# A change to a kernel

A Trainium2 kernel in raw Bass. Each change is traced through the code before it is run; then its result is given, and at the end why.

## The inputs

From the reference program:

~~~python
D_MODEL = 1024
BATCH = 1
SEQ = 512
DEPTH = 2
A_HEADS = 8
A_HEAD_DIM = 64
IDX_HEADS = 8
IDX_DIM = 64
TOPK_MAX = 256
B_HEADS = 8
Q_RANK = 256
KV_RANK = 128
NOPE_DIM = 64
ROPE_DIM = 32
V_DIM = 64
ROPE_THETA = 10000.0
NUM_BUCKETS = 32
MAX_DISTANCE = 128
D_FF = 2816
CONV_WIDTH = 3
Q_BLOCK = 128
LN_EPS = 1e-5
RMS_EPS = 1e-6
DEEPNORM_ALPHA = (2 * DEPTH) ** 0.25
DEEPNORM_BETA = (8 * DEPTH) ** -0.25
A_WIDTH = A_HEADS * A_HEAD_DIM
B_WIDTH = B_HEADS * V_DIM
SPLIT_SIZES = (A_WIDTH, A_WIDTH, A_WIDTH, IDX_HEADS * IDX_DIM, IDX_DIM, IDX_HEADS,
               Q_RANK, KV_RANK, ROPE_DIM, D_MODEL, D_MODEL)
IN_WIDTH = sum(SPLIT_SIZES)
CHUNK = 64
N_A_LAYERS = DEPTH // 2
N_B_LAYERS = DEPTH - N_A_LAYERS
RET_HEADS = 8
RET_QK_DIM = D_MODEL // RET_HEADS
RET_V_DIM = 2 * RET_QK_DIM
RET_QK_WIDTH = RET_HEADS * RET_QK_DIM
RET_WIDTH = RET_HEADS * RET_V_DIM
RET_IN_WIDTH = 2 * RET_QK_WIDTH + 2 * RET_WIDTH
DIFF_HEADS = 8
DIFF_V_DIM = 2 * DIFF_HEAD_DIM
EPS = 1e-6
def setup_inputs(seed=0):
    out = dict(first_inputs(seed))
    for name, value in second_inputs(seed + 1).items():
        if name != "x":
            out[name + "_2"] = value
    return out
def setup_inputs(seed=0):
    import zlib
    import numpy as np
    out = dict(_drawn_inputs(seed))
    spreads = {}
    factors = {'rel_bias': 8.0,
     'b_ada': 4.835,
     'q_norm_g': 8.0,
     'kv_norm_g': 8.0,
     'conv_b': 8.0,
     'kv_norm_2': 3.154,
     'lam_q2_2': 25.488,
     'lam_k2_2': 200.0,
     'sub_norm_b_2': 119.314,
     'lam_k1_2': 4.104}
    for name, (base, spread) in spreads.items():
        noise = np.random.default_rng([zlib.crc32(name.encode()), seed]).standard_normal(out[name].shape)
        drawn = base * np.exp(spread * noise) if base else spread * noise
        out[name] = jnp.asarray(drawn.astype(out[name].dtype))
    for name, factor in factors.items():
        out[name] = (out[name] * factor).astype(out[name].dtype)
    return out
~~~

## The kernel

This version passes the check below. Parts that the changes do not touch are left out, as marked.

~~~python
import math
from contextlib import ExitStack
import numpy as np
import concourse.bass as bass
from concourse import mybir
fp32 = mybir.dt.float32
fp32r = mybir.dt.float32r
bf16 = mybir.dt.bfloat16
i32 = mybir.dt.int32
ALU = mybir.AluOpType
ACT = mybir.ActivationFunctionType
P = 128
D = 1024
S = 512
DEPTH = 2
KD = D // P
NB = S // P
H = 8
HD = 64
# ... lines 20 to 29 left out
SLOT = 2048
GSLOT = 11 * P
KB = 1024
# ... lines 33 to 44 left out
C_ID, C_ONE, C_MEAN, C_TRI, C_INV, C_SGN, C_LNE, C_RMSE, C_SEL, C_HALF, C_HOT, C_THR, NC = (
# ... lines 46 to 83 left out
def build(nc, a):
    ctx = ExitStack()
    with ctx:
        base = -(-nc.sbuf_base // 64) * 64
        def sb(name, shape, at, dt=fp32):
            return nc.alloc_sbuf_tensor_at(name, shape, dt, offset=base + int(at))
        def sem(name):
            return ctx.enter_context(nc.semaphore(name))
# ... lines 92 to 95 left out
        h_hi = sb("h_hi", [P, KD, S], 64 * KB, fp32r)
        h_lo = sb("h_lo", [P, KD, S], 80 * KB, fp32r)
        at = 96 * KB
        fixed = {}
        def keep(name, cols, dt=fp32):
            nonlocal at
            fixed[name] = sb(name, [P, cols], at, dt)
            at += -(-cols * 4 // 32) * 32
# ... lines 104 to 107 left out
        par = [keep(f"par{i}", NP1) for i in range(DEPTH)]
        assert at - par_at >= 4 * S
        par2 = keep("par2", NP2)
        mod = [keep(f"mod{i}", 48) for i in range(DEPTH)]
# ... lines 112 to 114 left out
        esum = keep("esum", 64)
        rsum = keep("rsum", 64)
# ... lines 117 to 123 left out
        ident, ones, mean_w = ck[:, C_ID:C_ID + P], ck[:, C_ONE:C_ONE + P], ck[:, C_MEAN:C_MEAN + P]
# ... lines 125 to 127 left out
        gates_b = sb("gates_b", [P, KD, S], 141 * KB)
# ... lines 129 to 133 left out
        iw_row = sb("iw_row", [H, S], 161 * KB)
        c_hi = sb("c_hi", [P, 3, S], 181 * KB, fp32r)
# ... lines 136 to 146 stand in the diff
        OM = [sb(f"OM{i}", [P, 512], (181 + 2 * i) * KB) for i in range(NB)]
        qa = sb("qa", [P, 4, S], 125 * KB)
# ... lines 149 to 151 left out
        yb_hi = sb("yb_hi", [P, 4, S], 173 * KB, fp32r)
# ... lines 153 to 223 left out
        banks = [ctx.enter_context(nc.psum_tensor(f"bank{i}", [P, 512], fp32)) for i in range(8)]
# ... lines 225 to 233 left out
        tile_evac = sem("tile_evac")
# ... lines 235 to 276 left out
        exp_done = sem("exp_done")
        t_done = sem("t_done")
# ... lines 279 to 285 stand in the diff
        ys_lo = sem("ys_lo")
        q_rope = sem("q_rope")
# ... lines 288 to 370 left out
        units = [(i, h) for i in range(NB) for h in range(H)]
        NU = len(units)
        def aidx(l, kind):
            return 2 * l + 1 - kind
# ... lines 375 to 387 left out
        BESIDE_TILE, BESIDE_LAST = (TILE_GB, TILE_QK, TILE_GA, TILE2_G2), (KD - 1, KD - 1, KD - 1, KD - 1)
# ... lines 389 to 392 left out
        OUT_FIRST = (7, 4)
        OUT_BANKS = (0, 1, 5, 6, 0, 1, 0, 1)
# ... lines 395 to 402 left out
        BIAS_BANKS = (2, 3, 6, 7)
# ... lines 404 to 406 left out
        def _(sp):
# ... lines 408 to 420 left out
            def weights_loop(l, m, count, src, at):
                with sp.Fori(0, count // 2) as it:
                    for s in range(2):
                        sp.wait_ge(w_ready, it * 2 + (slot_no(l, m) + s - 1))
                        cols = src.shape[-1]
# ... lines 426 to 441 left out
            for l in range(DEPTH):
# ... lines 443 to 469 left out
                for u, (i, h) in enumerate(units):
                    U = aidx(l, 0) * NU + u
                    if u < 4:
# ... lines 473 to 475 left out
                        sp.wait_ge(s_done, aidx(l, 0) * NU)
# ... lines 477 to 506 left out
            sp.wait_ge(rest_done, 2 * DEPTH)
            sp.wait_ge(std_done, 2 * DEPTH)
# ... lines 509 to 613 left out
            def chain(ins):
                nonlocal n_pool
                n_pool += 1
                ins.then_inc(pool_c, 1)
                pool.wait_ge(pool_c, n_pool)
# ... lines 619 to 659 left out
        def _(pe):
            def wait_slot(l, m):
                pe.wait_ge(w_ready, slot_no(l, m) + 1)
            def wait_bank(l, t, nbanks=4):
                pe.wait_ge(tile_evac, tdone(l, t - nbanks))
            def mm3(out, w, cols, xh, xl, first, last):
                nc.tensor.matmul(out, w[0][:, cols], xh, start=first, stop=False)
                nc.tensor.matmul(out, w[0][:, cols], xl, start=False, stop=False)
                return nc.tensor.matmul(out, w[1][:, cols], xh, start=False, stop=last)
            def split(l, m):
                r = slot_no(l, m) % 2
                return w_hi[r], w_lo[r]
# ... lines 672 to 676 left out
            def tiles_loop(l, m, t, slots, after_slot=None):
                n = slot_no(l, m)
                with pe.Fori(0, slots // 2) as it:
                    for s in range(2):
                        pe.wait_ge(w_ready, it * 2 + (n + s + 1))
                        for q in range(2):
                            tt = t + 2 * s + q
                            pe.wait_ge(tile_evac, it * 4 + tdone(l, tt - 4))
                            tile(banks[tt % 4][:, :], split(l, m + s), q * D, h_hi, h_lo, KD).then_inc(tile_done, 1)
# ... lines 686 to 706 left out
            def bias_unit(i, G):
                n = (i + 1) * P
                bank = banks[BIAS_BANKS[G % 4]]
# ... lines 710 to 713 left out
                for part in range(3):
                    for g in range(4):
                        ins = nc.tensor.matmul(bank[32 * g:32 * g + 32, 0:n], wb[part][:, min(g, 1), :],
# ... lines 717 to 734 left out
            for i, G in BIAS_UNITS:
# ... lines 736 to 740 left out
                if G in (16, 23, 27):
                    ada_columns((16, 23, 27).index(G))
# ... lines 743 to 748 stand in the diff
                pe.wait_ge(tile_evac, tdone(l, (TILE_VA if kind == 0 else TILE_UV) - 1))
                if kind == 0:
# ... lines 751 to 754 left out
                def head_pair(t):
                    i, h = units[t]
                    n = (i + 1) * P
                    pe.wait_ge(logit, A * NU + t)
                    if t == 0:
                        pe.wait_ge(tile_evac, tdone(l, TILE_VA + 1))
                    for c in range(2):
                        rows = slice(c * HD, (c + 1) * HD)
                        nc.tensor.matmul(banks[4 + c][:, 0:n], q[rows, h // 2, i * P:(i + 1) * P], kk[rows, h // 2, 0:n],
                                         start=True, stop=True).then_inc(s_done, 1)
                def first_branch(k0):
                    if k0 == 0:
# ... lines 767 to 772 stand in the diff
                    if kind == 0 and t == NU + 2:
                        first_branch(0)
                    if kind == 0 and t == NU + 3:
                        first_branch(2).then_inc(tile_done, 1)
                    if t < NU and kind == 1:
                        i, h = units[t]
                        U = A * NU + t
# ... lines 780 to 786 left out
                    if 2 <= t <= NU + 1:
                        u = t - 2
                        i, h = units[u]
                        U = A * NU + u
                        pe.wait_ge(exp_done, U + 1)
                        if U >= 2:
                            pe.wait_ge(pt_evac, U - 1)
# ... lines 794 to 796 left out
                            pe.wait_ge(ada_mod, 3 * l + 2)
                        for b in range(i + 1):
# ... lines 799 to 824 stand in the diff
                        if k == 0:
# ... lines 826 to 833 stand in the diff
            def stat(w, bank, src, f, first=0):
                return nc.tensor.matmul(banks[bank][:, :], w, src, start=(f == first), stop=(f == KD - 1))
            def by_token(bank, src):
                for b in range(NB):
                    ins = nc.tensor.matmul(banks[bank][:, b * P:(b + 1) * P], src[:, b * P:(b + 1) * P], mean_w,
# ... lines 839 to 847 left out
            def norm_stats(l, which, f):
# ... lines 849 to 853 left out
                elif f == 7:
# ... lines 855 to 862 left out
                    for b in range(NB):
                        ins = nc.tensor.matmul(banks[6][:, b * P:(b + 1) * P], ln_tok[:, 8 + b:9 + b].broadcast_to([P, P]),
                                               ident, start=True, stop=True)
                    ins.then_inc(rep_done, 1)
                    keep_warm(0, 5)
            def slot_tiles(l, m, t):
                wait_slot(l, m)
                for q in range(2):
                    wait_bank(l, t + q)
                    tile(banks[(t + q) % 4][:, :], split(l, m), q * D, h_hi, h_lo, KD).then_inc(tile_done, 1)
            def first_slot(l, m, t, xh, xl, high, n_high, low, n_low, nbanks=4):
# ... lines 874 to 877 left out
                for k in range(KD + 1):
                    if k < KD:
                        pe.wait_ge(high, n_high + k + 1)
                        for q in range(2):
                            cols = slice(q * D + k * P, q * D + (k + 1) * P)
# ... lines 883 to 892 left out
            for l in range(DEPTH):
# ... lines 894 to 939 left out
                w = split(l, SLOT_UQ)
                wkv = split(l, SLOT_UKV)
# ... lines 942 to 954 left out
                for m in range(NB):
# ... lines 956 to 959 left out
                    mm3(banks[UV_BANKS[m]][:, :], (c_hi[:, 2, m * P:(m + 1) * P], c_lo[:, 2, m * P:(m + 1) * P]), slice(0, P),
# ... lines 961 to 966 left out
                A = aidx(l, 1)
                pe.wait_ge(logit, NU * (A + 1))
                pe.wait_ge(pt_evac, NU * (A + 1))
                for half in range(2):
# ... lines 971 to 982 stand in the diff
                            ins = mm3(banks[4 + m][:, :], (h_hi[:, kk, m * P:(m + 1) * P], h_lo[:, kk, m * P:(m + 1) * P]),
                                      slice(0, P), w[0][:, k * 512:(k + 1) * 512], w[1][:, k * 512:(k + 1) * 512],
# ... lines 985 to 990 left out
                pe.wait_ge(logit, NU * (aidx(l, 0) + 1))
                pe.wait_ge(pt_evac, NU * (aidx(l, 0) + 1))
                for f in range(1, KD):
# ... lines 994 to 997 left out
                    tile(banks[4 + f % 4][:, :], split(l, SLOT_BR + f // 4), (f % 4) * 512, yb_hi, yb_lo, 4
                         ).then_inc(tile_done, 1)
                for f in range(KD):
# ... lines 1001 to 1006 left out
                    tile(banks[f % 4][:, :], split(l, m), (f % 4) * 512, h_hi, h_lo, 4).then_inc(tile_done, 1)
                first_slot(l, SLOT_OUT, TILE_OUT, m_hi, m_lo, br_hi, KD * l, tile_evac, tdone(l, TILE_BRA) - 1)
                norm_stats(l, 0, 1)
                for f in range(2, KD):
# ... lines 1011 to 1013 left out
                    if f < 7:
                        ins = tile(banks[OUT_BANKS[f]][:, :], split(l, SLOT_OUT + f // 2), (f % 2) * D, m_hi, m_lo, KD)
                    else:
                        tile(banks[1][:, :], split(l, SLOT_OUT + 3), D, m_hi, m_lo, 5, last=False)
# ... lines 1018 to 1044 left out
            def swap_loop(l, m, t, slots, dst, swaps, matrix, which, tables):
# ... lines 1046 to 1052 left out
                def turned(j, it=0):
# ... lines 1054 to 1056 left out
                    tile(banks[j % 4][:, :], split(l, m + j // 2), (j % 2) * D, h_hi, h_lo, KD).then_inc(tile_done, 1)
# ... lines 1058 to 1101 left out
            pe.wait_ge(sq_used, KD * (2 * DEPTH + 1))
# ... lines 1103 to 1161 left out
            def out_a(f, it=0):
                pe.wait_ge(w_ready, it * 2 + (slot_no(2, SLOT2_OUTA + f) + 1))
                pe.wait_ge(tile_evac, it * 2 + tdone(2, TILE2_OUTA + f - 2))
                tile(banks[f % 2][:, :], split(2, SLOT2_OUTA + f % 2), 0, y_hi, y_lo, 16).then_inc(tile_done, 1)
# ... lines 1166 to 1177 left out
            for g in range(2):
                for half in range(2):
                    w = split(2, SLOT2_V2 + 2 * g + half)
                    wait_slot(2, SLOT2_V2 + 2 * g + half)
                    for b in range(NB):
# ... lines 1183 to 1193 left out
                        if b % 2:
                            f = 4 * g + 2 * half + b // 2
                            if f == 0:
                                pe.wait_ge(qk_ready, 2 + 24)
                                pe.wait_ge(x_ready, KD * 2 * DEPTH + 3)
# ... lines 1199 to 1201 left out
                            for c in range(NB):
                                ins = nc.tensor.transpose(banks[4 + f % 2][:, c * P:(c + 1) * P], x[:, f, c * P:(c + 1) * P],
                                                          ident)
                            ins.then_inc(xt_done, 1)
                    if g == 0 and half == 0:
                        pe.wait_ge(sq_used, KD * (2 * DEPTH + 3))
# ... lines 1208 to 1211 left out
            def gate_step(tt, k):
# ... lines 1213 to 1216 left out
                ins = mm3(banks[2 + tt % 2][:, :], split(2, m), slice((tt % 2) * D + k * P, (tt % 2) * D + (k + 1) * P),
                          h_hi[:, k, :], h_lo[:, k, :], k == 0, k == KD - 1)
# ... lines 1219 to 1223 left out
            UB = 2 * DEPTH * NU
            OUT_BANK = (3, 4, 5, 6, 0, 1, 3, 4)
            def out_step(g, k):
# ... lines 1227 to 1229 left out
                    wait_slot(2, SLOT2_OUTB + s)
                    pe.wait_ge(ry_lo, NB * H + 2 * i + k // 4 + 1)
# ... lines 1232 to 1238 stand in the diff
                w = split(2, SLOT2_OUTB + s) if s < 2 else (wo[2 * s - 4], wo[2 * s - 3])
                at = slice((k % 4) * 512, (k % 4) * 512 + 512)
                ins = mm3(banks[OUT_BANK[g]][:, :], (yo_hi[:, k, tokens], yo_lo[:, k, tokens]), slice(0, P),
# ... lines 1242 to 1244 left out
            def out_turn(i, c):
                bank = 7 if i == NB - 1 and c else 2
# ... lines 1247 to 1249 left out
                if bank == 2 and i + c:
                    pe.wait_ge(ry_mul, NB * H + 2 * i + c)
                for j in range(4):
                    ins = nc.tensor.transpose(banks[bank][:, j * P:(j + 1) * P],
                                              O2[i % 2][:, (4 * c + j) * P:(4 * c + j + 1) * P], ident)
                ins.then_inc(yt_done, 1)
            out_steps = [(g, k) for g in range(2 * NB) for k in range(KD)]
            taken = 0
            for t in range(NU + 3):
                if t < NU:
                    i, h = units[t]
                    n = (i + 1) * P
                    for c in range(2):
                        if t:
                            pe.wait_ge(logit, UB + 2 * (t - 1) + c + 1)
                        rows = slice(c * HD, (c + 1) * HD)
                        nc.tensor.matmul(banks[4 + c][:, 0:n], q2[rows, h, i * P:(i + 1) * P], k2[rows, h, 0:n],
                                         start=True, stop=True).then_inc(s_done, 1)
                if 2 <= t <= NU + 1:
                    u = t - 2
                    i, h = units[u]
                    pe.wait_ge(wd_ready, u + 1)
                    if u >= 2:
                        pe.wait_ge(pt_evac, UB + u - 1)
                    for b in range(i + 1):
                        ins = nc.tensor.transpose(banks[6 + u % 2][:, b * P:(b + 1) * P],
                                                  PD[u % 2][:, b * P:(b + 1) * P], ident)
                    ins.then_inc(t_done, 1)
                if 3 <= t <= NU + 2:
                    u = t - 3
# ... lines 1280 to 1286 stand in the diff
                    ins.then_inc(pv_done, 1)
                if t < len(BESIDE[3]):
# ... lines 1289 to 1301 left out
        def _(act):
# ... lines 1303 to 1305 left out
            def chain(ins):
                nonlocal n_act
                n_act += 1
                ins.then_inc(act_c, 1)
                act.wait_ge(act_c, n_act)
            def split_hi(l, m, cols=SLOT):
                n = slot_no(l, m)
                act.wait_ge(w_full[n % 2], 16 * (n // 2 + 1))
                A_(w_hi[n % 2][:, 0:cols], w_raw[n % 2][:, 0:cols], ACT.Copy).then_inc(w_hi_done, 1)
            def split_hi_loop(it, l, m):
                n = slot_no(l, m)
                act.wait_ge(w_full[n % 2], it * 16 + 16 * (n // 2 + 1))
                A_(w_hi[n % 2][:, :], w_raw[n % 2][:, :], ACT.Copy).then_inc(w_hi_done, 1)
            act.wait_ge(loaded, LOADS)
            A_(c_wide[:, :, :], csilu[:, :].rearrange("p (k o) -> p k o", o=1).broadcast_to([P, 8, 32]), ACT.Silu
# ... lines 1321 to 1325 left out
            def make_h(j):
                A_(h_hi[:, j, :], x[:, j, :], ACT.Identity, bias=mod[0][:, j:j + 1], scale=mod[0][:, 8 + j:9 + j]
# ... lines 1328 to 1341 left out
            for i, G in BIAS_UNITS:
# ... lines 1343 to 1345 left out
                if G in (10, 18, 23, 28):
                    half = (10, 18, 23, 28).index(G)
                    act.wait_ge(ada_row, half + 1)
                    A_(ada_rows[half][:, :], banks[4 + half % 2][:, :], ACT.Copy).then_inc(ada_copied, 1)
# ... lines 1350 to 1354 left out
                    for j in range(2):
                        make_h(j)
# ... lines 1357 to 1366 stand in the diff
                    act.wait_ge(q_sum, H * (l + 1))
                def weigh(t):
                    if t < NU:
                        U = Ai * NU + t
                        n = (units[t][0] + 1) * P
                        act.wait_ge(logit, U + 1)
                        A_(L[t % 3][:, 0:n], L[t % 3][:, 0:n], ACT.Exp, bias=nmax[:, t:t + 1], scale=-1.0,
                           accum_out=esum[:, t:t + 1]).then_inc(exp_done, 1)
                for t in range(NU + 8):
                    tt = ended(kind, t - 1)
                    if tt is not None:
                        act.wait_ge(tile_done, tdone(l, BESIDE_TILE[kind] + tt))
                        if kind:
# ... lines 1380 to 1386 stand in the diff
                        u = t - 2
# ... lines 1388 to 1404 stand in the diff
                    A_(ln_tok[:, 12:13], ln_eps, ACT.Sqrt)
                if split_after and f < 7:
# ... lines 1407 to 1416 left out
            def norm_tail(l, which, split_after):
# ... lines 1418 to 1421 left out
                A_(ht[0][:, :], banks[5][:, :], ACT.Copy).then_inc(rest_ready, 1)
                split_hi(l, *split_after)
                act.wait_ge(gb_ready, k + 1)
                for j in range(KD):
                    act.wait_ge(zn_ready, k * KD + j + 1)
                    A_(h_hi[:, j, :], banks[2 + j % 2][:, :], ACT.Identity, bias=ln_gb[:, 8 + j:9 + j]).then_inc(h_hid, 1)
# ... lines 1428 to 1432 left out
            for l in range(DEPTH):
# ... lines 1434 to 1438 left out
                for t in range(8):
                    if t < 4:
                        evac(l, t, iq[:, t, :]).then_inc(tile_evac, 1)
                    elif t == 4:
# ... lines 1443 to 1445 left out
                        A_(ik2[64:128, :], banks[0][0:64, :], ACT.Copy).then_inc(tile_evac, 1)
# ... lines 1447 to 1459 left out
                for u in range(len(PAIRS) + 1):
                    tt = ended(2, u - 1)
                    if u < len(PAIRS):
                        n = (PAIRS[u][0] + 1) * P
                        for c in range(2):
                            s_ = banks[4 + 2 * (u % 2) + c][:, 0:n]
                            act.wait_ge(idx_s, NI * l + 2 * u + c + 1)
                            A_(s_, s_, ACT.Relu, scale=HD ** -0.5).then_inc(idx_relu, 1)
# ... lines 1468 to 1478 left out
                    if u == 7:
                        for j in range(3):
                            act.wait_ge(c_norm, 3 * l + j + 1)
                            A_(c_hi[:, j, :], c_raw[:, j, :], ACT.Copy).then_inc(c_hid, 1)
# ... lines 1483 to 1486 left out
                for pos, (what, j) in enumerate(UPS):
                    b = banks[pos % 4]
                    act.wait_ge(tile_done, tdone(l, TILE_UQ + pos))
                    if what == "q":
                        if j == H - 1:
                            n = slot_no(l, SLOT_QK)
                            act.wait_ge(w_full[n % 2], 16 * (n // 2 + 1))
                            A_(w_hi[n % 2][:, 0:1024], w_raw[n % 2][:, 0:1024], ACT.Copy).then_inc(w_half, 1)
                        act.wait_ge(q_rope, H * l + j + 1)
                        A_(qm[0:64, j, :], b[0:64, :], ACT.Copy).then_inc(tile_evac, 1)
                        if j == H - 1:
                            A_(w_hi[n % 2][:, 1024:SLOT], w_raw[n % 2][:, 1024:SLOT], ACT.Copy).then_inc(w_hi_done, 1)
                    else:
                        if j == 0:
                            act.wait_ge(ada_used, 2 * (12 * l + 9))
                        A_(km[0:64, 2 * j, :], b[0:64, :], ACT.Copy)
                        A_(km[0:64, 2 * j + 1, :], b[64:128, :], ACT.Copy).then_inc(tile_evac, 1)
                A_(ln_tok[:, 13:14], ln_eps, ACT.Exp)
                act.wait_ge(tile_done, tdone(l, TILE_UV + 3))
                split_hi(l, SLOT_UKV + 2)
                softmax(l, 1)
# ... lines 1508 to 1521 stand in the diff
                        A_(h_hi[:, f, :], qa[:, f, :], ACT.Copy).then_inc(ys_hi, 1)
                    if f % 4 == 3:
                        act.wait_ge(tile_done, tdone(l, TILE_BRB + f))
                        split_hi(l, SLOT_BR + f // 4 + 2)
                for f in range(KD + 1):
# ... lines 1527 to 1529 left out
                    if f < KD:
                        act.wait_ge(br_sum, l * KD + f + 1)
                        A_(m_hi[:, f, :], banks[f % 4][:, :], ACT.Copy).then_inc(br_hi, 1)
                        if l == 0:
                            A_(x[:, f, :], x[:, f, :], ACT.Copy, scale=ALPHA).then_inc(x_alpha, 1)
# ... lines 1535 to 1538 left out
                with act.Fori(0, KF // 2) as it:
                    for s in range(2):
# ... lines 1541 to 1555 left out
                        A_(u_hi[:, bass.ds(it * 2 + s, 1), :].rearrange("p o s -> p (o s)"), banks[4 + s][:, :], ACT.Copy
                           ).then_inc(u_hid, 1)
                for f in range(KD):
                    act.wait_ge(half_done, HALVES * l + 2 + f)
                    cols = GSLOT if f < KD - 1 else SLOT
# ... lines 1561 to 1565 left out
            def take_h(chunks):
                for j in chunks:
                    act.wait_ge(h_tmp, j + 1)
                    A_(h_hi[:, j, :], ht[j % 2][:, :], ACT.Copy).then_inc(h_hid, 1)
# ... lines 1570 to 1586 left out
            for g in range(4):
                act.wait_ge(half_done, DEPTH * HALVES + g + 1)
                split_hi(2, SLOT2_V + 2 * g + 2)
                for f in range(4 * g, 4 * g + 4) if g < 2 else ():
                    x_shift(3, (f,))
                    act.wait_ge(x_ready, KD * 3 + f + 1)
                    act.wait_ge(sq_used, KD * 2 * DEPTH + f - 1)
# ... lines 1594 to 1599 left out
            def ret_hi(U):
                h, i = divmod(U, NB)
                act.wait_ge(ry_mul, U + 1)
                A_(y_hi[:, 2 * h:2 * h + 2, i * P:(i + 1) * P], yt[U % 2][:, :, :], ACT.Copy).then_inc(ry_hi, 1)
# ... lines 1604 to 1618 left out
            for f in range(KD):
                act.wait_ge(tile_done, tdone(2, TILE2_OUTA + f))
                act.wait_ge(sq_used, k0 + f - 1)
                bank = banks[OUT_FIRST[f] if f < 2 else f % 2]
                A_(sqp[f % 2][:, :], bank[:, :], ACT.Square, scale=1.0 / 32).then_inc(sq_ready, 1)
                A_(y2[:, f, :], bank[:, :], ACT.Copy).then_inc(tile_evac, 1)
                split_hi(2, SLOT2_OUTA + f + 2)
            for f in range(KD):
                if f < 3:
                    act.wait_ge(x_ready, KD * 2 * DEPTH + f + 1)
# ... lines 1629 to 1634 left out
                A_(h_hi[:, f, :], banks[2 + f % 2][:, :], ACT.Copy).then_inc(h_hid, 1)
            raw_loop(SLOT2_K2, TILE2_K2, 4, k2)
            for f in range(KD):
                act.wait_ge(sq_used, KD * (2 * DEPTH + 2) + f - 1)
# ... lines 1639 to 1643 left out
            for g in range(2):
                xt_copy(4 * g)
                xt_copy(4 * g + 1)
                act.wait_ge(half_done, DEPTH * HALVES + 4 + g + 1)
# ... lines 1648 to 1662 left out
            UB = 2 * DEPTH * NU
# ... lines 1664 to 1669 left out
            def out_hi(i, c):
                act.wait_ge(ry_mul, NB * H + 2 * i + c + 1)
                A_(yo_hi[:, 4 * c:4 * c + 4, i * P:(i + 1) * P],
                   yd[c][:, :].rearrange("p (j q) -> p j q", j=4), ACT.Copy).then_inc(ry_hi, 1)
            for t in range(NU + 4):
# ... lines 1675 to 1680 left out
                if t < NU:
                    n = (units[t][0] + 1) * P
                    for c in range(2):
                        act.wait_ge(logit, UB + 2 * t + c + 1)
                        e = EX[2 * (t % 2) + c]
                        A_(e[:, 0:n], e[:, 0:n], ACT.Exp, bias=nmax[:, 2 * t + c:2 * t + c + 1], scale=-1.0,
                           accum_out=esum[:, 2 * t + c:2 * t + c + 1]).then_inc(exp_done, 1)
                if 2 <= t <= NU + 1:
                    u = t - 2
# ... lines 1690 to 1701 stand in the diff
                        act.wait_ge(o_sq, u)
                    A_(osq[:, :], O2[i % 2][:, h * P:(h + 1) * P], ACT.Square, scale=(P * RMS_EPS) ** -0.5,
# ... lines 1704 to 1706 left out
                if t in (18, 22):
# ... lines 1708 to 1710 left out
                    A_(wo[0 if t == 18 else 2][:, :], w_raw[n % 2][:, :], ACT.Copy).then_inc(w_hi_done, 1)
# ... lines 1712 to 1720 left out
        def _(dve):
# ... lines 1722 to 1725 left out
            def chain(ins):
                nonlocal n_dve
                n_dve += 1
                ins.then_inc(dve_c, 1)
                dve.wait_ge(dve_c, n_dve)
# ... lines 1731 to 1792 left out
            def ada_take(l, group):
                dve.wait_ge(ada_sum, 3 * l + group + 1)
                cols = (slice(0, 16), slice(16, 36), slice(36, 48))[group]
# ... lines 1796 to 1824 left out
            def first_lo(j):
# ... lines 1826 to 1831 left out
                V.tensor_tensor(h_lo[:, j, :], banks[4 + j % 2][:, :], f32(h_hi[:, j, :]), ALU.subtract).then_inc(h_ready, 1)
            def logits(l, kind, t):
                Ai = aidx(l, kind)
                i, h = units[t]
                U = Ai * NU + t
                n = (i + 1) * P
                ps, out = banks[4 + t % 2][:, 0:n], L[t % 3][:, 0:n]
# ... lines 1839 to 1849 left out
            def softmax(l, kind):
                Ai = aidx(l, kind)
                if kind == 1:
                    dve.wait_ge(q_sum, H * (l + 1))
                for t in range(NU + 8):
                    if t < NU:
# ... lines 1856 to 1873 stand in the diff
                            rest = rest[:18 + AHEAD]
                        n = NU if kind else 2 * H
# ... lines 1876 to 1882 stand in the diff
            AHEAD = 7
            def topk_loop(i, steps):
# ... lines 1885 to 1905 left out
            def residual(l, which, t, f):
# ... lines 1907 to 1924 left out
                bank = f % 2 if which else OUT_BANKS[f]
# ... lines 1926 to 1956 left out
            def norm_tail(l, which):
# ... lines 1958 to 1967 left out
                V.reciprocal(ln_tok[:, 8:12], ln_tok[:, 4:8]).then_inc(inv_ready, 1)
# ... lines 1969 to 1997 left out
            for l in range(DEPTH):
# ... lines 1999 to 2050 left out
                for h in range(H):
# ... lines 2052 to 2056 left out
                    V.tensor_tensor(q_cos[h % 2][64:96, :], b[64:96, :], rope[64:96, 0:S], ALU.mult)
                    V.tensor_tensor(q_sin[h % 2][64:96, :], b[96:128, :], rope[96:128, S:2 * S], ALU.mult
# ... lines 2059 to 2071 left out
                    ins = V.tensor_copy(vm[:, m, :], banks[UV_BANKS[m]][:, :])
                    if m >= 2:
                        ins.then_inc(tile_evac, 3 if m == 2 else 1)
# ... lines 2075 to 2081 stand in the diff
                for f in range(KD):
                    dve.wait_ge(tile_done, tdone(l, TILE_BRB + f))
                    dve.wait_ge(sig_ready, KD * l + f + 1)
                    V.tensor_tensor(gates_b[:, f, :], gates_b[:, f, :], banks[4 + f % 4][:, :], ALU.mult).then_inc(tile_evac, 1)
                    if f < 4:
                        dve.wait_ge(ys_hi, 4 * l + f + 1)
                        V.tensor_tensor(h_lo[:, f, :], qa[:, f, :], f32(h_hi[:, f, :]), ALU.subtract).then_inc(ys_lo, 1)
# ... lines 2089 to 2091 left out
                for f in range(KD + 1):
                    if f < KD:
# ... lines 2094 to 2096 left out
                        V.tensor_tensor(b, b, gates_b[:, f, :], ALU.add).then_inc(br_sum, 1)
# ... lines 2098 to 2180 left out
            V.reciprocal(ln_tok[:, 4:8], ln_tok[:, 0:4]).then_inc(ms_ready, 1)
# ... lines 2182 to 2237 left out
            def normed(f):
                if f >= 4:
                    dve.wait_ge(x_pool if f == KD - 1 else x_ready, 1 if f == KD - 1 else KD * 2 * DEPTH + f - 3)
# ... lines 2241 to 2245 left out
            def key_lo(j):
                dve.wait_ge(h_hid, KD * hidx(2, 1) + j + 1)
                V.tensor_tensor(h_lo[:, j, :], banks[2 + j % 2][:, :], f32(h_hi[:, j, :]), ALU.subtract).then_inc(h_ready, 1)
# ... lines 2249 to 2281 left out
            UB = 2 * DEPTH * NU
            def head_norm(i):
                o = O2[i % 2][:, :].rearrange("p (h d) -> p h d", h=H)
                dve.wait_ge(fac_ready, i + 1)
                V.tensor_tensor(o, o, fac[:, 8 * i:8 * i + 8].rearrange("p (h o) -> p h o", o=1).broadcast_to([P, H, P]),
                                ALU.mult).then_inc(o_norm, 1)
            def out_gate(i, c):
# ... lines 2289 to 2291 left out
                dve.wait_ge(yt_done, 2 * DEPTH * NB + 2 * i + c + 1)
# ... lines 2293 to 2295 left out
            for t in range(NU + 3):
                if t < NU:
                    n = (units[t][0] + 1) * P
                    for c in range(2):
                        dve.wait_ge(s_done, UB + 2 * t + c + 1)
                        if t >= 2:
                            dve.wait_ge(wd_ready, t - 1)
                        V.tensor_tensor_reduce(out=EX[2 * (t % 2) + c][:, 0:n], in0=banks[4 + c][:, 0:n],
                                               in1=causal[:, 512 - n:512], scale=-(HD ** -0.5), scalar=3.0e38, op0=ALU.add,
# ... lines 2305 to 2310 left out
                if 1 <= t <= NU:
                    u = t - 1
                    n = (units[u][0] + 1) * P
                    ratio = rsum[:, 2 * u + 1:2 * u + 2]
                    dve.wait_ge(exp_done, UB + 2 * u + 2)
                    chain(V.reciprocal(ratio, esum[:, 2 * u + 1:2 * u + 2]))
                    chain(V.scalar_tensor_tensor(ratio, esum[:, 2 * u:2 * u + 1], small[:, 4:5], ratio, ALU.mult, ALU.mult))
                    if u >= 2:
                        dve.wait_ge(t_done, UB + u - 1)
                    V.scalar_tensor_tensor(PD[u % 2][:, 0:n], EX[2 * (u % 2) + 1][:, 0:n], ratio,
                                           EX[2 * (u % 2)][:, 0:n], ALU.mult, ALU.add).then_inc(wd_ready, 1)
# ... lines 2322 to 2328 stand in the diff
                if t >= 13 and (t - 13) % H == 0:
                    head_norm((t - 13) // H)
# ... lines 2331 to 2352 left out
def kernel(x, c, positions, rel_bias, w_ada, b_ada, w_in, q_norm_g, w_uq, kv_norm_g, w_ukv, w_branch_a, w_branch_b,
# ... lines 2354 to 2358 left out
    def cols(v, n):
# ... lines 2360 to 2371 left out
    for l in range(DEPTH):
        w = np.asarray(w_in[l])
        at = np.cumsum([0, 512, 512, 512, 512, 64, 8, 256, 128, 32, 1024, 1024])
        qa, ka, va, iq, ik, iw, cq, ckv, kr, ga, gb = [w[:, p:q] for p, q in zip(at[:-1], at[1:])]
# ... lines 2376 to 2402 left out
        cols(sub_norm_b_2[0], 1), np.broadcast_to(lam, (P, 256))], axis=1)
    rel = np.asarray(rel_bias)
    before = np.concatenate([np.zeros((1, H), f), rel[:-1]])
# ... lines 2406 to 2426 left out
~~~

## The check

Each version is built for the chip and then run in the instruction-level simulator with its race detector on. The run must end, and the outputs must be finite and agree with the reference within bounds. A version can fail by a data race, a semaphore race, a deadlock, NaN or inf, wrong values, a read of memory that it has not written, or a refusal by the build. The simulator fills memory that was never written with NaN and refuses most reads of bytes that still belong to an earlier tile.

## Change 1, to the kernel above

~~~diff
--- before.py
+++ after.py
@@ -136,11 +136,10 @@
         c_lo = sb("c_lo", [P, 3, S], 187 * KB, fp32r)
         c_raw = sb("c_raw", [P, 3, S], 193 * KB)
         L = [sb(f"L{i}", [P, S], (189 + 2 * i) * KB) for i in range(3)]
-        PT = [sb(f"PT{i}", [P, S], (195 + 2 * i) * KB) for i in range(2)]
+        PT = [sb(f"PT{i}", [P, S], (195 * KB, 197 * KB, 203 * KB + 512, 205 * KB + 512)[i]) for i in range(4)]
         sel = sb("sel", [P, 1152], 199 * KB)
         sel_at = {1: 0, 2: 256, 3: 640}
-        O = [sb(f"O{i}", [P, 512], 203 * KB + 512 + 2 * KB * i) for i in range(2)]
-        q_cos, q_sin = (L[2], PT[1]), (PT[0], O[0])
+        q_cos, q_sin = (L[2], PT[1]), (PT[0], PT[2])
         qm = sb("qm", [P, H, S], 141 * KB)
         km = sb("km", [P, H, S], 157 * KB)
         vm = sb("vm", [P, NB, 512], 173 * KB)
@@ -279,7 +278,10 @@
         pt_evac = sem("pt_evac")
         pv_done = sem("pv_done")
         o_evac = sem("o_evac")
+        rsum_ready = sem("rsum_ready")
         yt_done = sem("yt_done")
+        yt_mul = sem("yt_mul")
+        o_copied = sem("o_copied")
         yt_hi = sem("yt_hi")
         yt_lo = sem("yt_lo")
         ys_hi = sem("ys_hi")
@@ -743,6 +745,13 @@
                 if G == 29:
                     ada_columns(3).then_inc(ada_sum, 1)
             pe.wait_ge(par_loaded, 16 * 4)
+            def spread_sums(A, i, bank):
+                pe.wait_ge(rsum_ready, A * NB + i + 1)
+                for h in range(H):
+                    c, p = h % 2, h // 2
+                    ins = nc.tensor.matmul(bank[c * HD:(c + 1) * HD, p * P:(p + 1) * P],
+                                           rsum[:, H * i + h:H * i + h + 1].broadcast_to([P, HD]), ident, start=True, stop=True)
+                ins.then_inc(yt_done, 1)
             def attention(l, kind):
                 A = aidx(l, kind)
                 q, kk, v = (qa, ka, va) if kind == 0 else (qm, km, vm)
@@ -767,6 +776,17 @@
                         wait_slot(l, SLOT_BR)
                         pe.wait_ge(logit, NU * (A + 1))
                     return tile(banks[4][:, :], split(l, SLOT_BR), k0 * P, yb_hi, yb_lo, 2, k0, k0 == 0, k0 == 2)
+                def value_pair(k):
+                    i, h = units[2 * k]
+                    pe.wait_ge(pt_evac, A * NU + 2 * k + 2)
+                    if k % (H // 2) == 0 and i:
+                        pe.wait_ge(o_evac, A * NB + (i if kind == 0 else i - 1))
+                    for b in range(i + 1):
+                        for c in range(2):
+                            ins = nc.tensor.matmul(banks[i % 2][c * HD:(c + 1) * HD, h // 2 * P:(h // 2 + 1) * P],
+                                                   v[:, b, (h + c) * HD:(h + c + 1) * HD],
+                                                   PT[(2 * k + c) % 4][:, b * P:(b + 1) * P], start=(b == 0), stop=(b == i))
+                    ins.then_inc(pv_done, 1)
                 for t in range(NU + 6):
                     if t < NU and kind == 0 and t % 2 == 0:
                         head_pair(t)
@@ -799,26 +819,10 @@
                             ins = nc.tensor.transpose(banks[6 + u % 2][:, b * P:(b + 1) * P],
                                                       L[u % 3][:, b * P:(b + 1) * P], ident)
                         ins.then_inc(t_done, 1)
-                    if 3 <= t <= NU + 2:
-                        u = t - 3
-                        i, h = units[u]
-                        U = A * NU + u
-                        pe.wait_ge(pt_evac, U + 1)
-                        if U >= 2:
-                            pe.wait_ge(o_evac, U - 1)
-                        for b in range(i + 1):
-                            ins = nc.tensor.matmul(banks[u % 2][:, 0:HD], PT[u % 2][:, b * P:(b + 1) * P],
-                                                   v[:, b, h * HD:(h + 1) * HD], start=(b == 0), stop=(b == i))
-                        ins.then_inc(pv_done, 1)
-                    if kind == 0 and t >= 5 and (t - 5) % H == H - 1:
-                        i = (t - 5) // H
-                        pe.wait_ge(o_evac, A * NU + H * (i + 1))
-                        if i:
-                            pe.wait_ge(yt_hi, A * NB + i)
-                        for j in range(4):
-                            ins = nc.tensor.transpose(banks[2][:, j * P:(j + 1) * P], O[i % 2][:, j * P:(j + 1) * P],
-                                                      ident)
-                        ins.then_inc(yt_done, 1)
+                    if t % 2 == 0 and 4 <= t <= NU + 2:
+                        value_pair((t - 4) // 2)
+                    if kind == 0 and t >= 10 and (t - 10) % H == 0:
+                        spread_sums(A, (t - 10) // H, banks[((t - 10) // H + 1) % 2])
                     for tt, k in BESIDE[kind][t] if t < len(BESIDE[kind]) else ():
                         m = (SLOT_QK if kind else SLOT_GB) + tt // 2
                         cols = slice((tt % 2) * D + k * P, (tt % 2) * D + (k + 1) * P)
@@ -826,8 +830,8 @@
                             wait_slot(l, m)
                             if kind and tt == 0:
                                 pe.wait_ge(lo_helped, l + 1)
-                            wait_bank(l, BESIDE_TILE[kind] + tt, 5 if kind and tt == 0 else 1 + kind)
-                        ins = mm3(banks[3 - tt % 2 if kind else 3][:, :], split(l, m), cols, h_hi[:, k, :], h_lo[:, k, :],
+                            wait_bank(l, BESIDE_TILE[kind] + tt, 5 if kind and tt == 0 else 2)
+                        ins = mm3(banks[3 - tt % 2][:, :], split(l, m), cols, h_hi[:, k, :], h_lo[:, k, :],
                                   k == 0, k == KD - 1)
                         if k == KD - 1:
                             ins.then_inc(tile_done, 1)
@@ -971,12 +975,10 @@
                     w = split(l, SLOT_VA + half)
                     wait_slot(l, SLOT_VA + half)
                     if half:
-                        pe.wait_ge(o_evac, NU * (A + 1))
+                        pe.wait_ge(o_evac, NB * (A + 1))
                         pe.wait_ge(tile_evac, tdone(l, TILE_VA - 1))
                         for i in range(NB):
-                            for j in range(4):
-                                ins = nc.tensor.transpose(banks[i][:, j * P:(j + 1) * P], OM[i][:, j * P:(j + 1) * P], ident)
-                            ins.then_inc(yt_done, 1)
+                            spread_sums(A, i, banks[i])
                     for m in range(NB):
                         for k in range(4):
                             kk = 4 * half + k
@@ -1232,7 +1234,7 @@
                 if k == 0 and g in (1, 2):
                     pe.wait_ge(logit, UB + 2 * NU)
                 if k == 0 and g in (4, 5):
-                    pe.wait_ge(o_evac, UB + NU - 5 + g)
+                    pe.wait_ge(o_evac, 2 * DEPTH * NB + NU - 5 + g)
                 if k == 0 and g >= 6:
                     pe.wait_ge(y_squared, g - 5)
                     pe.wait_ge(yg_ready, g - 5)
@@ -1280,7 +1282,7 @@
                     i, h = units[u]
                     pe.wait_ge(pt_evac, UB + u + 1)
                     if u >= 2:
-                        pe.wait_ge(o_evac, UB + u - 1)
+                        pe.wait_ge(o_evac, 2 * DEPTH * NB + u - 1)
                     for b in range(i + 1):
                         ins = nc.tensor.matmul(banks[u % 2][:, 0:P], PT2[u % 2][:, b * P:(b + 1) * P],
                                                v2[:, b, h * P:(h + 1) * P], start=(b == 0), stop=(b == i))
@@ -1357,10 +1359,10 @@
             def evac(l, t, out, nb=4, **how):
                 act.wait_ge(tile_done, tdone(l, t))
                 return A_(out, banks[t % nb][:, :], how.pop("func", ACT.Copy), **how)
-            def outputs(kind, Ai, i, bank):
-                act.wait_ge(yt_done, Ai * NB + i + 1)
-                out = (yb_hi if kind else qa)[:, :, i * P:(i + 1) * P]
-                A_(out, bank[:, :].rearrange("p (j q) -> p j q", j=4), ACT.Copy).then_inc(yt_hi, 1)
+            def outputs(l, i):
+                act.wait_ge(yt_mul, l * NB + i + 1)
+                A_(yb_hi[:, :, i * P:(i + 1) * P], banks[i][:, :].rearrange("p (j q) -> p j q", j=4), ACT.Copy
+                   ).then_inc(yt_hi, 1)
             def softmax(l, kind):
                 Ai = aidx(l, kind)
                 if kind == 1:
@@ -1380,7 +1382,7 @@
                             out, scale = (qa[:, tt, :], HD ** -0.5) if tt < 4 else (ka[:, tt - 4, :], 1.0)
                             A_(out, banks[3 - tt % 2][:, :], ACT.Copy, scale=scale).then_inc(tile_evac, 1)
                         else:
-                            A_(gates_b[:, tt, :], banks[3][:, :], ACT.Copy).then_inc(tile_evac, 1)
+                            A_(gates_b[:, tt, :], banks[3 - tt % 2][:, :], ACT.Copy).then_inc(tile_evac, 1)
                     if kind:
                         weigh(t)
                     if 2 <= t <= NU + 1:
@@ -1388,17 +1390,19 @@
                         U = Ai * NU + u
                         n = (units[u][0] + 1) * P
                         act.wait_ge(t_done, U + 1)
-                        if U >= 2:
-                            act.wait_ge(pv_done, U - 1)
-                        A_(PT[u % 2][:, 0:n], banks[6 + u % 2][:, 0:n], ACT.Copy).then_inc(pt_evac, 1)
+                        act.wait_ge(pv_done, Ai * NU // 2 + max(0, (u - 4) // 2 + 1))
+                        A_(PT[u % 4][:, 0:n], banks[6 + u % 2][:, 0:n], ACT.Copy).then_inc(pt_evac, 1)
                     if kind == 0:
                         weigh(t)
                     if tt is not None and tt in (1, 3, 5):
                         split_hi(l, (SLOT_QK if kind else SLOT_GB) + tt // 2 + 2)
                     if t == NU + 1:
                         split_hi(l, (SLOT_QK if kind else SLOT_GB) + 5)
-                    if kind == 0 and t >= 6 and (t - 6) % H == H - 1:
-                        outputs(kind, Ai, (t - 6) // H, banks[2])
+                    if kind == 0 and t >= 11 and (t - 11) % H == 0:
+                        i = (t - 11) // H
+                        act.wait_ge(pv_done, (Ai * NU + H * (i + 1)) // 2)
+                        A_(qa[:, :, i * P:(i + 1) * P], banks[i % 2][:, :].rearrange("p (j q) -> p j q", j=4), ACT.Copy
+                           ).then_inc(o_copied, 1)
             def norm_tile(l, which, t, f, split_after=None):
                 k = 2 * l + which
                 if f == 0:
@@ -1508,14 +1512,14 @@
                 act.wait_ge(half_done, HALVES * l + 1)
                 split_hi(l, SLOT_VA + 2)
                 for i in range(NB):
-                    outputs(1, aidx(l, 1), i, banks[i])
+                    outputs(l, i)
                 for m in range(NB):
                     act.wait_ge(tile_done, tdone(l, TILE_VA + m))
                     A_(va[:, m, :], banks[4 + m][:, :], ACT.Copy).then_inc(tile_evac, 1)
                 split_hi(l, SLOT_VA + 3)
                 softmax(l, 0)
                 act.wait_ge(tile_evac, tdone(l, TILE_GB + 7))
-                act.wait_ge(yt_hi, NB * (aidx(l, 0) + 1))
+                act.wait_ge(o_evac, NB * (aidx(l, 0) + 1))
                 for f in range(KD):
                     A_(gates_b[:, f, :], gates_b[:, f, :], ACT.Sigmoid).then_inc(sig_ready, 1)
                     if f < 4:
@@ -1690,12 +1694,12 @@
                     n = (units[u][0] + 1) * P
                     act.wait_ge(t_done, UB + u + 1)
                     if u >= 2:
-                        act.wait_ge(pv_done, UB + u - 1)
+                        act.wait_ge(pv_done, UB // 2 + u - 1)
                     A_(PT2[u % 2][:, 0:n], banks[6 + u % 2][:, 0:n], ACT.Copy).then_inc(pt_evac, 1)
                 if 4 <= t <= NU + 3:
                     u = t - 4
                     i, h = units[u]
-                    act.wait_ge(o_evac, UB + u + 1)
+                    act.wait_ge(o_evac, 2 * DEPTH * NB + u + 1)
                     if h == 0 and i >= 2:
                         act.wait_ge(fac_ready, i - 1)
                     if u:
@@ -1856,18 +1860,21 @@
                         logits(l, kind, t)
                     if kind and t == 0:
                         ada_take(l, 1)
-                    if 3 <= t <= NU + 2:
-                        u = t - 3
-                        i, h = units[u]
-                        U = Ai * NU + u
-                        dve.wait_ge(exp_done, U + 1)
-                        chain(V.reciprocal(rsum[:, u:u + 1], esum[:, u:u + 1]))
-                        dve.wait_ge(pv_done, U + 1)
-                        if kind == 0 and h == 0 and i >= 2:
-                            dve.wait_ge(yt_done, Ai * NB + i - 1)
-                        o = OM[i] if kind == 1 else O[i % 2]
-                        V.tensor_scalar(o[:, h * HD:(h + 1) * HD], banks[u % 2][:, 0:HD], rsum[:, u:u + 1], None,
-                                        ALU.mult).then_inc(o_evac, 1)
+                    if t >= 10 and (t - 10) % H == 0:
+                        i = (t - 10) // H
+                        dve.wait_ge(exp_done, Ai * NU + H * (i + 1))
+                        V.reciprocal(rsum[:, H * i:H * i + H], esum[:, H * i:H * i + H]).then_inc(rsum_ready, 1)
+                    if t >= 12 and (t - 12) % H == 0:
+                        i = (t - 12) // H
+                        if kind:
+                            dve.wait_ge(pv_done, (Ai * NU + H * (i + 1)) // 2)
+                            V.tensor_copy(OM[i][:, :], banks[i % 2][:, :]).then_inc(o_evac, 1)
+                        else:
+                            dve.wait_ge(yt_done, Ai * NB + i + 1)
+                            dve.wait_ge(o_copied, l * NB + i + 1)
+                            V.tensor_tensor(qa[:, :, i * P:(i + 1) * P], qa[:, :, i * P:(i + 1) * P],
+                                            banks[(i + 1) % 2][:, :].rearrange("p (j q) -> p j q", j=4), ALU.mult
+                                            ).then_inc(o_evac, 1)
                     if t < (NU if kind else 2 * H):
                         rest = [(i, e) for i in ((1, 2) if kind else (3,)) for e in range(-1, TOPK // 8 + 1)]
                         if kind:
@@ -1876,7 +1883,7 @@
                         for i, e in rest[len(rest) * t // n:len(rest) * (t + 1) // n]:
                             topk_step(i, e)
             def outputs(l, i):
-                dve.wait_ge(yt_hi, aidx(l, 1) * NB + i + 1)
+                dve.wait_ge(yt_hi, l * NB + i + 1)
                 at = (slice(None), slice(0, 4), slice(i * P, (i + 1) * P))
                 V.tensor_tensor(yb_lo[at], banks[i][:, :].rearrange("p (j q) -> p j q", j=4), f32(yb_hi[at]), ALU.subtract
                                 ).then_inc(yt_lo, 1)
@@ -2075,7 +2082,10 @@
                 softmax(l, 1)
                 topk_loop(2, TOPK // 8 + 1 - AHEAD)
                 topk_step(2, TOPK // 8)
-                dve.wait_ge(yt_done, NB * (aidx(l, 1) + 1))
+                for i in range(NB):
+                    dve.wait_ge(yt_done, NB * aidx(l, 1) + i + 1)
+                    V.tensor_tensor(banks[i][:, :], banks[i][:, :], OM[i][:, :], ALU.mult).then_inc(yt_mul, 1)
+                dve.wait_ge(yt_mul, NB * (l + 1))
                 for i in range(NB):
                     outputs(l, i)
                 softmax(l, 0)
@@ -2322,7 +2332,7 @@
                 if 3 <= t <= NU + 2:
                     u = t - 3
                     i, h = units[u]
-                    dve.wait_ge(pv_done, UB + u + 1)
+                    dve.wait_ge(pv_done, UB // 2 + u + 1)
                     if h == 0 and i >= 2:
                         dve.wait_ge(yt_done, 2 * DEPTH * NB + 2 * (i - 1))
                     V.tensor_copy(O2[i % 2][:, h * P:(h + 1) * P], banks[u % 2][:, 0:P]).then_inc(o_evac, 1)
~~~

### Trace

1. The hunks, in order.
- PT grows from two 2 KiB buffers to four, at 195, 197, 203.5 and 205.5 KB. O goes, and q_sin's second buffer becomes PT[2].
- Semaphores rsum_ready, yt_mul and o_copied are new.
- spread_sums broadcasts reciprocal sums into a PSUM bank and increments yt_done.
- value_pair replaces the per-head PV matmul: two heads at once, transposed, into bank i%2, with one pv_done per pair.
- The O transposes into bank 2 go. Kind-0 GB tiles alternate banks 3 and 2.
- The half==1 transposes of OM become spread_sums into banks 0..3.
- Final-phase counts move to 2*DEPTH*NB for o_evac and UB//2 for pv_done.
- ACT: outputs only for kind 1, a PT wait on pairs, and a kind-0 copy of the bank into qa.
- DVE: one reciprocal per block, an OM copy (kind 1), a qa multiply in place (kind 0), and a PSUM multiply by OM before outputs.

2. Space. sel is 1152*4 = 4608 bytes from 199 KB, so it ends at 203.5 KB, where PT[2] begins. PT[3] ends at 207.5 KB, exactly where O[1] ended. PT[2] holds O[0]'s old bytes, so q_sin does not move. PT[2] and PT[3] are now written in kind 1, when O was idle. Both engines begin kind 1 with `wait_ge(q_sum, H * (l + 1))`, which covers q_cos and q_sin. Whether another left-out tensor lies at 203.5–207.5 KB is not printed.

3. Shapes in value_pair. lhsT is v[:, b, 64 columns] (128 keys by 64), rhs is PT (128 keys by 128 tokens), and the output is 64 by 128 at partitions 0 or 64, columns h//2*128. For k=0, h=0: heads 0 and 1 use PT[0] and PT[1]. For k=3, h=6: columns 384:512 and PT[2], PT[3]. Four pairs fill the whole bank. In spread_sums the product with ident gives rsum[token] on 64 rows, with c = h%2 and p = h//2, the same layout.

4. Do the start flags destroy sums? The Trainium skill's PSUM page says a starting matmul clears bits over the bank and the quadrants it writes, and leaves the data. c=0 takes quadrants 0–1 and c=1 quadrants 2–3, so the interleaved groups over b are independent. An earlier pair is complete before the next start, so only its bits go. The sums survive.

5. PT reuse. ACT waits `pv_done, Ai * NU // 2 + max(0, (u - 4) // 2 + 1)`. For u=0..3 this is Ai*16, every earlier pair. u=4 and 5 want one more (pair 0, which held PT[0] and PT[1]). u=6 wants two, and u=31 wants 14, which is pair 13 (units 26 and 27; 27%4=3). These are right.

6. Kind-0 bank rotation. Block i's pairs run at t = 8i+4..8i+10 in bank i%2, and spread_sums(i) at t=8i+10 writes bank (i+1)%2. Is that bank free? For i=1, bank 0 held block 0. The k=4 pair had waited o_evac A*NB+1, and that DVE multiply itself waited on o_copied, so ACT has read bank 0. Block 1's pairs then enter bank 1, whose spread DVE has consumed by that same count. For i=3 the wait is A*NB+3, with the same result. For i=0, bank 1 last held kind-1 products: pair 0 waits on pt_evac, hence exp_done, hence a kind-0 logit, which DVE issues after all its outputs(l, i), each of which waited for yt_hi. Both readers are finished.

7. Deadlock in kind 0, at t=12. PE issues head_pair(12) first, then the transposes for u=10, then value_pair(4), which needs o_evac A*NB+1. DVE at t=12 does logits(12) (its scores already issued), then needs yt_done (PE t=10) and o_copied (ACT t=11). ACT at t=11 needs t_done for u=9 (PE t=11), logits 11 (DVE t=11) and pair 3 (PE t=10, which needs pt_evac of u=7 from ACT t=9). Each need points to an earlier step. spread_sums at PE t=10 needs the DVE reciprocal at t=10, which needs exps 0..7. The last round is PE 34, ACT 35 and DVE 36, inside loops of 38, 40 and 40. No cycle shows.

8. qa overwritten in place. head_pair reads block i's columns of qa as queries. ACT overwrites them after pv_done Ai*16+4(i+1), which follows pt_evac, exp and logits of all eight heads of the block, so their score matmuls are over. DVE multiplies after o_copied. ACT reads qa for h_hi only after `o_evac, NB * (aidx(l, 0) + 1)`, and DVE's later read follows ys_hi.

9. Kind 1. Block i enters bank i%2 after o_evac A*NB+i-1: block 2 needs block 0's copy, block 3 needs block 1's. At half==1 PE waits o_evac NB*(A+1) before overwriting banks 0 and 1, and the QK tiles' tile_evac before banks 2 and 3. DVE waits yt_done, multiplies the bank by OM[i] in place (one PSUM input, a 4-byte output, as the skill's PSUM page requires) and increments yt_mul. ACT's outputs(l, i) waits yt_mul l*NB+i+1, and DVE's low part waits yt_hi l*NB+i+1. yt_hi now counts kind 1 only: 4 for l=0, 8 for l=1, matching. OM is read by the engine that wrote it, but o_evac, PE and yt_done lie between.

10. rsum and esum reuse, since the chains went. Does kind 0 overwrite rsum before PE reads kind 1's? DVE waits all four yt_done first. The next layer follows kind 0's yt_done waits likewise. esum is rewritten by exps that wait on logits issued after those waits. Safe.

11. GB tiles in banks 3 and 2. With wait_bank 2, tt=2 (bank 3) needs tile TILE_GB+0 evacuated; tt=1 (bank 2) needs TILE_GB-1. Is bank 2 still being read by DVE's outputs? Bank 3 is read last of the four and was already tile 0's bank, with bank 2's read ahead of it on the same DVE queue. The start-of-attention waits at 751–754 are left out. ACT's evacuation also moves to banks[3 - tt % 2].

12. Final counts. pv_done is 4 attentions × 16 = 64 = UB//2 (UB=128). o_evac is 4×4 = 16 = 2*DEPTH*NB. yt_done stays 4 per attention, so its 2*DEPTH*NB base holds.

13. Weighing. No printed line fails. The riskiest new access is spread_sums into the other value bank, closed by `pe.wait_ge(o_evac, A * NB + (i if kind == 0 else i - 1))`. What is left is an unseen alias at 203.5–207.5 KB in kind 1, and unseen waits with old counts. The forecast is that the version passes.

Verdict before the run: it passes the check (chance of passing: 79 in 100).

### Result

The version passed the check. It also gave the right result on a Trainium2 chip.

## Why change 1 passed

A near version deadlocked:

~~~text
DeadlockException: Deadlock detected!
simulate(): machine quiescent with 41 timeline(s) still parked — deadlock:
  core 0 I-1024: parked on SemWait { wait: SyncWait { sync_type: semaphore, id: 105, ant_name: Some("w_hi_done"), wait_mode: sem_ge_reg, wait_value: None, wait_reg: Some("Pool_tmp_1021") }, receive_overhead_ns: 35 }
  core 0 I-11875: parked on SemWait { wait: SyncWait { sync_type: semaphore, id: 109, ant_name: Some("tile_done"), wait_mode: sem_ge_imm, wait_value: Some(52), wait_reg: None }, receive_overhead_ns: 8 }
[cut]
~~~

From that version to this one:

~~~diff
--- before.py
+++ after.py
@@ -1399,4 +1399,9 @@
                     if t == NU + 1:
                         split_hi(l, (SLOT_QK if kind else SLOT_GB) + 5)
+                    if kind == 0 and t >= 11 and (t - 11) % H == 0:
+                        i = (t - 11) // H
+                        act.wait_ge(pv_done, (Ai * NU + H * (i + 1)) // 2)
+                        A_(qa[:, :, i * P:(i + 1) * P], banks[i % 2][:, :].rearrange("p (j q) -> p j q", j=4), ACT.Copy
+                           ).then_inc(o_copied, 1)
             def norm_tile(l, which, t, f, split_after=None):
                 k = 2 * l + which
~~~

It holds because each wait of the new kind-0 round has an incrementer that runs earlier. The easiest place to break is the hand-over of `qa`. DVE at t=12 waits `dve.wait_ge(o_copied, l * NB + i + 1)` before it multiplies and increments `o_evac`. The only printed increment of `o_copied` is ACT's copy at t=11, which ends in `).then_inc(o_copied, 1)` and itself waits for pairs that PE issued by t=10.

The near version lacks exactly that block. There `o_copied` stays at 0 and DVE parks for good at its first kind-0 block. `o_evac` then never reaches A*NB+1, and PE stops at `pe.wait_ge(o_evac, A * NB + (i if kind == 0 else i - 1))` in pair 4. The message fits: a wait on `tile_done` for 52 and a Pool wait on `w_hi_done` are likely downstream victims. The printed part does not show the `o_copied` wait, and the list is cut.

The rule comes from the code: a `wait_ge` needs increments that add up to at least the value it names. The copy also moves the products out of bank i%2 before that bank is reused. What dropping both the wait and the copy would do is not run.

The trace in hindsight. The forecast was right. Step 7 decided it: it followed DVE's t=12 need for "o_copied (ACT t=11)" back to PE t=10, the link whose removal deadlocks the near version. Step 8 adds that the copy follows all eight heads' scores. Step 13 ranked the `spread_sums` bank as riskiest; that is a sound risk, but the near version breaks elsewhere. The recounts agree: 14 pairs at u=31, last rounds at 34, 35 and 36, bases 64 and 16. Step 2's alias at 203.5 to 207.5 KB and step 11's start waits rested on left-out lines; step 9 inferred that `TILE_VA - 1` covers the QK tiles. The simulator pass settles these for the checker, and the chip run gave the right result.

To carry over. When a change adds a semaphore between engines, find the increment for each new wait, count it for the first block of each layer, and follow it back through the loop steps of every engine to work already issued.
